# A change to a kernel

A Trainium2 kernel in raw Bass. Each change is traced through the code before it is run; then its result is given, and at the end why.

## The inputs

From the reference program:

~~~python
D_MODEL = 1024
BATCH = 1
SEQ = 1024
DEPTH = 2
CHUNK = 64
Q_BLOCK = 128
RMS_EPS = 1e-6
N_BUCKETS = 32
MAX_DISTANCE = 128
A_HEADS = 4
A_HEAD_DIM = 64
A_V_DIM = 2 * A_HEAD_DIM
A_WIDTH = A_HEADS * A_V_DIM
B_HEADS = 8
B_HEAD_DIM = 64
B_WIDTH = B_HEADS * B_HEAD_DIM
IDX_HEADS = 8
IDX_DIM = 64
TOPK_MAX = 256
BIAS_HEADS = A_HEADS + B_HEADS
L0_WIDTH = A_WIDTH + B_WIDTH
L0_SIZES = (A_HEADS * 2 * A_HEAD_DIM, A_HEADS * 2 * A_HEAD_DIM, A_WIDTH,
            B_WIDTH, B_HEAD_DIM, B_HEAD_DIM,
            IDX_HEADS * IDX_DIM, IDX_DIM, IDX_HEADS,
            L0_WIDTH)
L0_COLS = sum(L0_SIZES)
C_HEADS = 16
C_NOPE = 64
C_ROPE = 32
C_V = 64
Q_LORA = 384
KV_LORA = 256
C_WIDTH = C_HEADS * C_V
ROPE_THETA = 10000.0
L1_SIZES = (Q_LORA, KV_LORA, C_ROPE, C_WIDTH)
L1_COLS = sum(L1_SIZES)
N_EVEN = (DEPTH + 1) // 2
N_ODD = DEPTH // 2
DEPTH_2 = 1
HEAD_DIM = 64
MIX_WIDTH = D_MODEL
ATTN_WIDTH = MIX_WIDTH // 2
FOURIER_WIDTH = MIX_WIDTH - ATTN_WIDTH
Q_PER_KV = 4
def setup_inputs(seed=0):
    out = dict(first_inputs(seed))
    for name, value in second_inputs(seed + 1).items():
        if name != "x":
            out[name + "_2"] = value
    return out
def setup_inputs(seed=0):
    import zlib
    import numpy as np
    out = dict(_drawn_inputs(seed))
    spreads = {}
    factors = {'e_norm': 3.543,
     'e_lam_k1': 5.14,
     'e_lam_q2': 5.408,
     'e_subln': 7.591,
     'o_norm': 8.0,
     'o_q_norm': 8.0,
     'o_kv_norm': 8.0,
     'final_norm': 2.769,
     'rel_bias_2': 4.604,
     'b_ada_2': 3.554,
     'norm_mix_g_2': 8.0,
     'norm_ffn_g_2': 8.0,
     'b_fourier_2': 8.0,
     'q_norm_g_2': 8.0,
     'k_norm_g_2': 8.0,
     'sink_2': 8.0}
    for name, (base, spread) in spreads.items():
        noise = np.random.default_rng([zlib.crc32(name.encode()), seed]).standard_normal(out[name].shape)
        drawn = base * np.exp(spread * noise) if base else spread * noise
        out[name] = __import__('jax').numpy.asarray(drawn.astype(out[name].dtype))
    for name, factor in factors.items():
        out[name] = (out[name] * factor).astype(out[name].dtype)
    return out
~~~

## The kernel

This version passes the check below. Parts that the changes do not touch are left out, as marked.

~~~python
import math
from contextlib import ExitStack
import numpy as np
import concourse.bass as bass
from concourse import mybir
F32 = mybir.dt.float32
F32R = mybir.dt.float32r
I32 = mybir.dt.int32
U32 = mybir.dt.uint32
ALU = mybir.AluOpType
ACT = mybir.ActivationFunctionType
AX = mybir.AxisListType
P = 128
SEQ = 1024
D = 1024
# ... lines 16 to 18 left out
NEG = -1.0e30
TAKEN = -3.0e38
CHUNK = 64
TOPK = 256
A_HEADS, A_DIM, A_V = 4, 64, 128
B_HEADS, B_DIM = 8, 64
# ... lines 25 to 28 left out
W_HEADS, W_KV, W_DIM = 8, 2, 64
# ... lines 30 to 36 left out
    def sb(self, name, shape, dtype=F32):
        return self.scope.enter_context(self.nc.sbuf_tensor(name, shape, dtype))
# ... lines 39 to 73 left out
        self.link = Chain(k, "tb_chain")
# ... lines 75 to 90 left out
        nc, link, ps, rows_ = self.nc, self.link, self.t.ps, self.t.bias_rows
        link.eng = e
# ... lines 93 to 97 left out
        nc, link = self.nc, self.link
# ... lines 99 to 108 left out
        nc, link, neg = self.nc, self.link, self.t.neglam
# ... lines 110 to 114 left out
    def __init__(self, k, tag, t, src, gain, hT, ndim=D, keep=None, banks=range(4), xbuf=None, junk=None):
        self.nc, self.t, self.src, self.gain, self.hT, self.ndim = k.nc, t, src, gain, hT, ndim
# ... lines 117 to 134 left out
        self.link = Chain(k, f"{tag}_chain")
# ... lines 136 to 158 left out
        for _ in self.dve_steps(e):
            pass
    def dve_steps(self, e):
        nc, link, stat = self.nc, self.link, self.stat
        link.eng = e
# ... lines 164 to 190 left out
class SummedNorm:
# ... lines 192 to 204 left out
        self.link = Chain(k, f"{tag}_chain")
# ... lines 206 to 214 left out
    def act_roots(self, e):
        e.wait_ge(self.eps_set, 1)
        self.nc.scalar.activation(self.warm[:], self.eps[:], ACT.Sqrt)
        for i in range(2 if self.twice else 1):
            e.wait_ge(self.sums, i + 1)
            self.nc.scalar.activation(self.stat[:, 0, :], self.stat[:, 2, :] if i else self.t.sums[:, 0, 0:NB], ACT.Sqrt,
                                      bias=self.eps[:], scale=1.0 / D).then_inc(self.root, 1)
    def dve_roots(self, e):
        V, link, t, stat = self.nc.vector, self.link, self.t, self.stat
        link.eng = e
        V.memset(self.eps[:], EPS).then_inc(self.eps_set, 1)
        first, second = t.sums[:, 0, 0:NB], t.sums[:, 1, 0:NB]
        part = lambda i, at: t.sums[:, i, at:at + 1]
# ... lines 228 to 279 left out
    def dve_low(self, e, b):
        high, low = (x[:, :, b * P:(b + 1) * P] for x in self.split)
        e.wait_ge(self.highs, b + 1)
        self.nc.vector.tensor_tensor(low, self.whole[b % 2], high.bitcast(F32), ALU.subtract).then_inc(self.done, 1)
# ... lines 284 to 320 left out
class Strip:
    def __init__(self, kind, n, loads, put, slot=None, tile=None, of=None):
        self.kind, self.n, self.loads, self.put, self.slot, self.tile, self.of = kind, n, loads, put, slot, tile, of
        self.wide = -(-n // P)
        self.groups = {"T": 2 * self.wide, "K": NB, "X": 2}[kind]
    def at(self, j):
        return divmod(j, self.wide) if self.kind == "T" else (j,)
    def needs(self, j):
        return j + 1 if self.kind == "K" else (self.at(j)[0] + 1) * NB // 2
class Projection:
    def __init__(self, k, tag, t, hT, kc, strips, wbuf, banks, norm=None, sequence=None):
        self.k, self.t, self.hT, self.kc, self.strips, self.w, self.banks = k, t, hT, kc, strips, wbuf, banks
# ... lines 333 to 336 left out
        self.sequence = sequence or [(i, j) for i, s in enumerate(strips) for j in range(s.groups)]
        self.turn = {item: g for g, item in enumerate(self.sequence)}
        self.slot = [i % 2 if s.slot is None else s.slot for i, s in enumerate(strips)]
        self.end = [1 + max(self.turn[i, j] for j in range(s.groups)) for i, s in enumerate(strips)]
# ... lines 341 to 352 left out
    def sp(self, e, after=(), before=None):
# ... lines 354 to 381 left out
    def pe_group(self, e, i, j):
        nc, hT = self.k.nc, self.hT
# ... lines 384 to 398 left out
        for c in range(self.kc):
            if s.kind == "T":
                half, col = s.at(j)
                m = min(P, s.n - col * P)
                last = nc.tensor.matmul(self.t.ps[0:m, bank, :], w[:, c, col * P:col * P + m],
                                        hT[:, c, half * 512:(half + 1) * 512],
                                        start=c == 0, stop=c == self.kc - 1)
            else:
                last = nc.tensor.matmul(self.t.ps[:, bank, 0:s.n], hT[:, c, j * P:(j + 1) * P],
# ... lines 408 to 423 left out
class SplitProjection(Projection):
    def __init__(self, k, tag, t, strips, wide, raw, banks, norm, high_at, sequence=None):
        high = [k.sb(f"{tag}_wh{i}", [P, KD, n], F32R) for i, n in enumerate(wide)]
        Projection.__init__(self, k, tag, t, None, KD, strips, high, banks, norm, sequence)
        self.raw, self.high_at = raw, high_at
        self.low = [k.sb(f"{tag}_wl{i}", [P, KD, n], F32R) for i, n in enumerate(wide)]
# ... lines 430 to 434 left out
        n, (_, ap) = self.strips[i].n, self.strips[i].loads[0]
# ... lines 436 to 465 left out
    def dve_low_half(self, e, i, half):
        n, slot = self.strips[i].n, self.slot[i]
        part = slice(half * KD // 2, (half + 1) * KD // 2)
        e.wait_ge(self.highs, 2 * i + half + 1)
        self.k.nc.vector.tensor_tensor(self.low[slot][:, part, 0:n], self.raw[half][:, :, 0:n],
# ... lines 471 to 497 left out
    def pe_group(self, e, i, j):
# ... lines 499 to 503 left out
        for c in range(KD):
            if c % (KD // 2) == 0:
                e.wait_ge(self.lows, 2 * i + c // (KD // 2) + 1)
            if s.kind == "T":
                half, col = s.at(j)
                out, wide, tokens = self.t.ps[:, bank, :], slice(col * P, col * P + P), slice(half * 512, (half + 1) * 512)
            else:
                out, wide, tokens = self.t.ps[:, bank, 0:s.n], slice(0, s.n), slice(j * P, (j + 1) * P)
            wh, wl = self.w[slot][:, c, wide], self.low[slot][:, c, wide]
# ... lines 513 to 537 left out
class GateTurnedSpill:
# ... lines 539 to 553 left out
    def store(self, e, strip):
        for n in range(strip * NB, strip * NB + NB):
            c, half = strip * 4 + n % 4, n % NB // 4
            e.wait_ge(self.ready, n + 1)
            e.dma_start(self.gateT_d[4 * half:4 * half + 4, :, c, :].rearrange("j p n -> p j n"),
                        self.tile[n % 2].rearrange("p (j n) -> p j n", n=P)).then_inc(self.stored[n % 2], 16)
    def wait_stored(self, e):
        for i in range(2):
            e.wait_ge(self.stored[i], 16 * NB)
class Map:
    def __init__(self, lhsT, rhs, width, adds, sink=None, stage=None):
        self.lhsT, self.rhs, self.width, self.adds, self.sink, self.stage = lhsT, rhs, width, adds, sink, stage
class Pair:
    def __init__(self, block, maps, values, chunk=None, joined=False, out=None, after=None):
        self.block, self.maps, self.values, self.chunk, self.joined = block, maps, values, chunk, joined
        self.out, self.after = out, after
        self.width = maps[0].width
        self.nk = self.width // P
        self.groups = [(c, min(4, self.nk - c)) for c in range(0, self.nk, 4)]
        self.sides = (0,) if joined else (0, 1)
class Turn:
    def __init__(self, n, engine, moved, slot, used):
        self.n, self.bank, self.engine, self.moved, self.slot, self.used = n, 4 + n % 2, engine, moved, slot, used
class PairAttention:
    def __init__(self, k, tag, t, pairs, scale, tiled, lhs_out, w_out, w_in, gate_in, add_end, q_ready=None, mover=None,
                 gate=None, aside=None, heads=0, gain=None, gained=None, tiles={}, sums=None, rows=None):
        self.k, self.t, self.pairs, self.scale, self.tiled = k, t, pairs, scale, tiled
        self.lhs_out, self.w_out, self.w_in, self.gate_in, self.add_end = lhs_out, w_out, w_in, gate_in, add_end
        self.q_ready, self.gate, self.aside, self.heads, self.gain, self.gained = q_ready, gate, aside, heads, gain, gained
# ... lines 583 to 585 left out
        sb, sem = k.sb, k.sem
        width = max(u.width for u in pairs)
        self.p = tiles.get("p") or [sb(f"{tag}_p{i}", [P, width]) for i in range(4)]
# ... lines 589 to 606 left out
        self.link = Chain(k, f"{tag}_dve_chain")
# ... lines 608 to 610 left out
        for u, pair in enumerate(pairs):
            for g in range(len(pair.groups)):
# ... lines 613 to 618 left out
            if heads and u % self.per == heads + 2:
                moved["dve"] += 1
                before = [x.used for x in self.turns.values() if x.n == n - 4]
                self.turns[u, "mix"] = Turn(n, "dve", moved["dve"], None, before[0])
                n += 1
            if rows and u >= 2 * self.per and u % self.per == rows.TURN:
                for i in range(2):
                    moved["act"] += 1
                    before = [x.used for x in self.turns.values() if x.n == n - 4]
                    self.turns[u, "row", i] = Turn(n, "act", moved["act"], None, before[0])
                    n += 1
            elif rows and u >= 2 * self.per and u % self.per == rows.TURN + 1:
                moved["act"] += 1
                before = [x.used for x in self.turns.values() if x.n == n - 4]
# ... lines 633 to 641 left out
    def S(self, u, side):
        if self.pairs[u].width > 512:
            return self.t.ps[:, 2 * side:2 * side + 2, :].rearrange("p b n -> p (b n)")
        return self.t.ps[:, 2 * side + u % 2, :]
    def steps(self):
# ... lines 647 to 656 left out
    def pe_scores(self, e, *heads):
        nc = self.k.nc
        todo = []
        for u, side in heads:
# ... lines 661 to 663 left out
            older = u - 1 if pair.width > 512 or u and self.pairs[u - 1].width > 512 else u - 2
            if older >= 0:
                e.wait_ge(self.exped, 2 * older + side + 1)
            todo += [(c, side, u) for c in range(0, pair.width, 512)]
        for c, side, u in sorted(todo):
            pair = self.pairs[u]
            m, c1 = pair.maps[side], min(c + 512, pair.width)
            last = nc.tensor.matmul(self.S(u, side)[:, c:c1], m.lhsT, m.rhs[:, c:c1], start=True, stop=True)
            if c1 == pair.width:
                last.then_inc(self.scored_by[side], 1)
    def pe_turn(self, e, u, g):
        nc, pair = self.k.nc, self.pairs[u]
        c, n = pair.groups[g]
# ... lines 677 to 687 left out
    def pe_sum(self, e, u):
# ... lines 689 to 696 left out
        for g, (c, n) in enumerate(pair.groups):
# ... lines 698 to 700 left out
            for j in range(n):
                first, stop = c + j == 0, c + j == pair.nk - 1
                for side in pair.sides:
                    pT = self.pT[self.turns[u, g, side].slot][:, j * P:(j + 1) * P]
                    if pair.joined:
                        last = nc.tensor.matmul(self.t.ps[:, 6, 0:P], pT, pair.values(c + j, side), start=first, stop=stop)
                    else:
                        r = slice(64 * side, 64 * side + 64)
                        last = nc.tensor.matmul(self.t.ps[r, 6, 0:P], pair.values(c + j, side), pT, start=first, stop=stop)
# ... lines 710 to 731 left out
    def pe(self, e):
        for far, nxt, cur in self.steps():
            groups = len(self.pairs[cur].groups) if cur is not None else 0
            first = [(far, 0)] if far is not None else []
            second = [(nxt, 1)] if nxt is not None else []
            if self.tiled and far in (0, 1):
                first, second = ([(0, 0), (0, 1)], []) if far == 0 else ([(1, 0)], [])
            if self.heads:
                self.pe_scores(e, *second, *first)
            if groups:
                self.pe_turn(e, cur, 0)
            if not self.heads:
                self.pe_scores(e, *(second + first if self.tiled else second))
            if groups > 1:
# ... lines 746 to 751 left out
            if not self.tiled:
                self.pe_scores(e, *first)
# ... lines 754 to 770 left out
    def dve_move_mix(self, e, u):
# ... lines 772 to 779 left out
        self.k.nc.vector.scalar_tensor_tensor(flat(self.mixT[n % 2]), self.t.ps[:, x.bank, 0:self.heads * P], self.gain[:],
                                              flat(self.gate), ALU.mult, ALU.mult).then_inc(self.moved["dve"], 1)
    def move(self, e, engine, u, g):
        pair = self.pairs[u]
        n = pair.groups[g][1] * P
        for side in pair.sides:
# ... lines 786 to 789 left out
            if x.n >= 4:
                e.wait_ge(self.summed, self.in_order[x.n - 4].used)
# ... lines 792 to 796 left out
    def act_exp(self, e, u, side):
# ... lines 798 to 802 left out
        if m.sink is not None:
            nc.scalar.activation(self.stat[:, 4, s], m.sink, ACT.Exp, bias=self.stat[:, 1, s])
        nc.scalar.activation(self.p[2 * (u % 2) + side][:, 0:pair.width], self.S(u, side)[:, 0:pair.width], ACT.Exp,
                             bias=self.stat[:, 1, s], scale=self.scale,
# ... lines 807 to 816 left out
    def act(self, e):
        self.k.nc.scalar.activation(self.warm[:], self.t.ident[:, 0:1], ACT.Exp)
        for _, nxt, cur in self.steps():
# ... lines 820 to 823 left out
            if cur is not None:
                for g in range(len(self.pairs[cur].groups)):
# ... lines 826 to 841 left out
    def dve_top(self, e, u, side):
        nc, link, st, pair = self.k.nc, self.link, self.stat, self.pairs[u]
# ... lines 844 to 851 left out
        if m.adds[0][1] is None:
            c = m.adds[0][0]
            link(nc.vector.memset(S[0:CHUNK, c:c + CHUNK], NEG))
            link(nc.vector.reduce_max(top, S[:, 0:m.width], AX.X))
# ... lines 856 to 872 left out
    def dve_norm(self, e, u, side):
        nc, link, st, pair = self.k.nc, self.link, self.stat, self.pairs[u]
        v = 2 * u + side
        s, p = slice(v % 8, v % 8 + 1), self.p[2 * (u % 2) + side][:, 0:pair.width]
        if pair.joined:
            if side == 0:
                return
            s0, p0 = slice((v - 1) % 8, (v - 1) % 8 + 1), self.p[2 * (u % 2)][:, 0:pair.width]
# ... lines 881 to 895 left out
    def dve_out(self, e, u):
        nc, pair = self.k.nc, self.pairs[u]
        n = u // self.per
        if self.gate is not None and u % (self.per // 2) == 0 and not pair.joined:
# ... lines 900 to 914 left out
        if self.gate is not None:
            self.link(nc.vector.tensor_tensor(r, self.t.ps[:, 6, P:2 * P], self.gate[:, pair.chunk, :], ALU.mult))
# ... lines 917 to 919 left out
    def dve(self, e):
        self.link.eng = e
        for far, nxt, cur in self.steps():
            if cur is not None:
                for g in range(len(self.pairs[cur].groups)):
# ... lines 925 to 939 left out
    def load_gate(self, e, n, half, gateT_d):
# ... lines 941 to 946 left out
        e.dma_start(self.gate[:, c, :], gateT_d[self.order[n], :, c, :]).then_inc(self.gate_in[half], 16)
# ... lines 948 to 951 left out
    def store(self, e, n, dst):
        b = self.order[n]
        e.wait_ge(self.y_done, n + 1)
        e.dma_start(dst[b * P:(b + 1) * P, :], self.y[n % len(self.y)][:]).then_inc(self.y_stored[n % 2], 16)
# ... lines 956 to 982 left out
        self.link = Chain(k, "r_gain_chain")
# ... lines 984 to 991 left out
        self.link.eng = e
# ... lines 993 to 1066 left out
    def square(self, e, b, part=slice(0, D), col=None):
# ... lines 1068 to 1094 left out
        self.nc.scalar.activation(*self.moved(NB - 1, 2, 0), ACT.Copy).then_inc(self.act_moved, 1)
        self.square(e, NB - 1, slice(0, 512))
        e.wait_ge(*at.ended(1))
        self.square(e, NB - 1, slice(512, D), NB)
    def dve_end(self, e):
        e.wait_ge(self.turned, 4)
        self.nc.vector.tensor_copy(*self.moved(NB - 1, 3, 1)).then_inc(self.dve_moved, 1)
def offset_bias(tensor_ap, heads, first, n):
# ... lines 1103 to 1108 stand in the diff
    SEL_AT[_b] = _at
    _at += (_b + 1) * P
SEL_LEN = _at
def layer0(k, a, t):
    with ExitStack() as persist:
        k.scope = persist
        t.bias_rows = k.sb("bias_rows", [40, REL_LEN])
        qaT = k.sb("qaT", [P, A_HEADS, SEQ])
        kaT = k.sb("kaT", [P, A_HEADS, SEQ])
        va = k.sb("va", [P, NB, A_HEADS * A_V])
        qbT = k.sb("qbT", [P, B_HEADS // 2, SEQ])
        kb = k.sb("kb", [P, 1, SEQ])
        vw = k.sb("vw", [P, NB, B_DIM + 8])
        sel = k.sb("sel", [P, SEL_LEN])
        bias = k.sb("l0_bias", [P, A_HEADS + B_HEADS, 2 * P])
# ... lines 1124 to 1131 stand in the diff
    w = [k.sb(f"l0_w{i}", [P, KD, n]) for i, n in enumerate((512, 512, 72))]
    qiT = k.sb("qiT", [P, 4, SEQ])
    ki = k.sb("ki", [P, 1, SEQ])
    W = a["e_w_in"][0]
    col = lambda c, n: W[:, c:c + n]
    relu = [k.sb(f"l0_relu{i}", [P, SEQ]) for i in range(2)]
    best = k.sb("l0_best", [P, 8])
    gate = GateTurnedSpill(k, "l0", t.gateT_d)
    tables = Tables(k, a, t, gate.tile[0][0:32, :], gate.tile[1][0:8, :])
    norm = Norm(k, "n0", t, a["x"][0], a["e_norm_col"], hT,
                xbuf=[bias[:, 4 * i:4 * i + 4, :].rearrange("p h n -> p (h n)") for i in range(3)])
    last_sel = sel[:, SEL_AT[NB - 1]:SEL_AT[NB - 1] + SEQ]
    KI, QI, VA, WI, KB, VB, QA, KA, QB, G0, G1 = range(11)
    strips = [
        Strip("T", 72, [(0, col(2688, 72))], put_twice(nc, ki, 8, last_sel), 2),
        Strip("T", 512, [(0, col(2176, 512))], put_T(nc, qiT), 0),
        Strip("K", 512, [(0, col(1024, 512))], put_K(nc, va), 1),
        Strip("X", 8, [], put_turned(nc, vw, 64, 72), 2, last_sel, KI),
        Strip("T", P, [(0, col(2048, P))], put_twice(nc, kb, 64, norm.junk), 0),
        Strip("X", 64, [], put_turned(nc, vw, 0, 64), 2, norm.junk, KB),
        Strip("T", 512, [(0, col(0, 512))], put_T(nc, qaT), 1),
        Strip("T", 512, [(0, col(512, 512))], put_T(nc, kaT), 0),
        Strip("T", 512, [(0, col(1536, 512))], put_T(nc, qbT), 1),
        Strip("T", 512, [(0, col(2760, 512))], gate.put(0), 0),
        Strip("T", 512, [(0, col(3272, 512))], gate.put(1), 1),
    ]
    logits, cut, used = k.sem("l0_logits"), k.sem("l0_relu"), k.sem("l0_relu_used")
# ... lines 1159 to 1168 stand in the diff
    wide = lambda n: (work[n][0] + 1) * P
# ... lines 1170 to 1179 stand in the diff
        sequence.append(("logits", n))
    sequence += [("group", g) for g in groups]
    pr = Projection(k, "l0", t, hT, KD, strips, w, range(4, 8), norm, [x for what, x in sequence if what == "group"])
    with ExitStack() as s:
        block = s.enter_context(nc.Block())
        @block.sync
        def _(e):
# ... lines 1187 to 1192 left out
            pr.load(e, KI)
            norm.load(e, 3)
            pr.load(e, QI)
            for b in range(4, NB):
                norm.load(e, b)
            tables.load_lambda(e)
            for i in (KB, QA, KA, QB, G0, G1):
                pr.load(e, i)
# ... lines 1201 to 1215 stand in the diff
        @block.tensor
        def _(e):
            tables.pe(e)
            for what, n in sequence:
                if what == "norm":
                    norm.pe(e, n)
                    continue
# ... lines 1223 to 1229 left out
                b, h = work[n]
                if n:
                    e.wait_ge(cut, n)
                else:
                    e.wait_ge(norm.moved, NB * norm.NG)
                    e.wait_ge(pr.put, pr.turn[QI, 3] + 1)
                if (b, h) == (NB // 2, 0):
                    e.wait_ge(pr.put, pr.turn[QI, 7] + 1)
                width = (b + 1) * P
                for c in range(0, width, 512):
                    c1 = min(c + 512, width)
                    for d in range(2):
# ... lines 1242 to 1244 left out
                        if c1 == width:
                            last.then_inc(logits, 1)
        @block.scalar
        def _(e):
            norm.act(e, 0)
            norm.act(e, 1)
            for what, n in sequence:
# ... lines 1252 to 1255 left out
                if what == "group":
                    if n == (KI, 1):
# ... lines 1258 to 1260 left out
                e.wait_ge(logits, n + 1)
                if n >= 2:
                    e.wait_ge(used, n - 1)
                width = (work[n][0] + 1) * P
                nc.scalar.activation(relu[n % 2][:, 0:width],
                                     t.ps[:, 2 * (n % 2):2 * (n % 2) + 2, :].rearrange("p b n -> p (b n)")[:, 0:width],
                                     ACT.Relu).then_inc(cut, 1)
# ... lines 1268 to 1274 stand in the diff
                score = sel[:, SEL_AT[b]:SEL_AT[b] + width]
# ... lines 1276 to 1309 stand in the diff
        wo = k.sb("l0_wo", [P, KD, D])
        xb = [k.sb(f"l0_xb{i}", [P, D]) for i in range(2)]
        gT = k.sb("l0_gT", [P, KD, P])
        subln = k.sb("l0_subln", [P, 1])
        sq = k.sb("l0_sq", [P, A_V])
        ms = k.sb("l0_ms", [P, 4, A_HEADS])
        w_in, gain_in = k.sem("l0_wo_in"), k.sem("l0_subln_in")
        x_in = k.sems("l0_x_in", 2)
# ... lines 1318 to 1320 left out
        def near(h, b):
            return (0, bias[:, h, P:2 * P]) if b == 0 else ((b - 1) * P, bias[:, h, :])
# ... lines 1323 to 1337 left out
            def link(ins):
                nonlocal ops
                ops += 1
                ins.then_inc(done, 1)
                e.wait_ge(done, ops)
# ... lines 1343 to 1351 left out
        for n, b in enumerate(order):
# ... lines 1353 to 1355 left out
            for h in range(A_HEADS):
                maps = [Map(qaT[r, h, q], kaT[r, h, 0:w], w, [near(h, b)]) for r in halves]
                pairs.append(Pair(b, maps, lambda c, _, h=h: va[:, c, h * A_V:(h + 1) * A_V], joined=True,
                                  out=(n % 2, slice(h * A_V, (h + 1) * A_V)), after=lambda e, n=n, h=h: squares(e, n, h)))
            for c in range(B_HEADS // 2):
                maps = []
                for i, r in enumerate(halves):
                    adds = [near(A_HEADS + 2 * c + i, b)]
                    if b in SEL_AT:
                        adds.append((0, sel[:, SEL_AT[b]:SEL_AT[b] + w]))
                    maps.append(Map(qbT[r, c, q], kb[r, 0, 0:w], w, adds))
                pairs.append(Pair(b, maps, lambda j, _: vw[:, j, 0:B_DIM], A_HEADS + c))
        def add_end(e, n, y):
            e.wait_ge(x_in[n % 2], 16 * (n // 2 + 1))
            return nc.gpsimd.tensor_tensor(y[:], y[:], xb[n % 2][:], ALU.add)
        at = PairAttention(k, "a0", t, pairs, A_DIM ** -0.5, True, lambda n, b, c: at.mixT[n % 2][:, c, :], wo,
                           (w_in, 16), g_in, add_end, gate=gT, heads=A_HEADS, gain=subln, gained=gained,
                           sums=RowSums(k, "l0", t, [k.sb("l0_junk", [P, D])[:]]))
        block = scope.enter_context(nc.Block())
# ... lines 1375 to 1380 stand in the diff
            for n, b in enumerate(order):
                if n >= 2:
                    e.wait_ge(at.y_done, n - 1)
                e.dma_start(xb[n % 2][:], a["x"][0][b * P:(b + 1) * P, :]).then_inc(x_in[n % 2], 16)
                if n + 1 < NB:
                    for half in range(2):
                        at.load_gate(e, n + 1, half, t.gateT_d)
                if n:
                    at.store(e, n - 1, t.x1_d)
# ... lines 1390 to 1410 left out
def layer1(k, a, t, before):
    nc = k.nc
    KQ, KK = Q_LORA // P, KV_LORA // P
    with ExitStack() as persist:
# ... lines 1415 to 1421 left out
        with ExitStack() as proj:
            k.scope = proj
            gate = layer1_project(k, a, t, proj, lat, qlT, klT, raw, wkv, wkv_in, before)
# ... lines 1425 to 1431 left out
        return layer1_attend(k, a, t, kT, v, order, gate, q_in, q_stored, *rooms)
def layer1_project(k, a, t, scope, lat, qlT, klT, raw, wkv, wkv_in, before):
    nc = k.nc
    k.scope = scope
    hT = [k.sb(f"l1_hT{part}", [P, KD, SEQ], F32R) for part in "hl"]
# ... lines 1437 to 1440 left out
    norm = SummedNorm(k, "n1", t, t.x1_d, a["o_norm_col"], hT, whole, xbuf, before.order[NB - 1])
    flat = [x.rearrange("p c n -> p (c n)") for x in norm.whole]
    gate = GateTurnedSpill(k, "l1", t.gateT_d, [flat[0][:, 0:512], flat[0][:, 512:1024]])
# ... lines 1444 to 1446 left out
    pr = SplitProjection(k, "l1", t, [
        Strip("K", nl // 2, [(0, W[:, 0:nl // 2])], put_K(nc, lat, 0, nl // 2)),
        Strip("K", nl // 2, [(0, W[:, nl // 2:nl])], put_K(nc, lat, nl // 2, nl)),
        Strip("T", 512, [(0, W[:, nl:nl + 512])], gate.put(0)),
        Strip("T", 512, [(0, W[:, nl + 512:nl + 1024])], gate.put(1)),
    ], (512, 512), raw, range(4, 8), norm, {(4,): 1, (1, 3): G0, (G0, 1): G1})
    with ExitStack() as s:
        block = s.enter_context(nc.Block())
        @block.sync
        def _(e):
# ... lines 1457 to 1459 left out
            gate.store(e, 0)
# ... lines 1461 to 1465 left out
            gate.store(e, 1)
# ... lines 1467 to 1502 left out
    return gate
# ... lines 1504 to 1520 left out
        link = Chain(k, "l1_rot_chain")
# ... lines 1522 to 1635 left out
class Modulation:
    PARTS = 16
    BANK, COL = 6, 256
    def __init__(self, k, a, t):
        self.nc, self.t, self.W, self.bias = k.nc, t, a["w_ada_2"][0], a["b_ada_2_col"]
        self.n = 6 * D // self.PARTS
        self.steps = self.PARTS * KD // 2
# ... lines 1643 to 1656 left out
        part, c = i // 4, i % 4 * 2
        e.dma_start(self.w[i % 2][:], rows(self.W[c * P:(c + 2) * P, part * self.n:(part + 1) * self.n])).then_inc(self.w_in[i % 2], 16)
    def load_c(self, e):
        e.dma_start(self.c[:], self.c_dram).then_inc(self.c_in, 16)
        e.dma_start(self.b_col[:], self.bias).then_inc(self.b_in, 16)
# ... lines 1662 to 1666 left out
    def step(self, e, i):
        pool, part = self.nc.gpsimd, i // 4
# ... lines 1669 to 1682 left out
        if i + 2 < self.steps:
# ... lines 1684 to 1699 left out
def layer1_attend(k, a, t, kT, v, order, gate, q_in, q_stored, room, room1, room2, room3, room4):
    nc = k.nc
    with ExitStack() as scope:
# ... lines 1703 to 1713 left out
        for n, b in enumerate(order):
            w = (b + 1) * P
            for c in range(C_HEADS // 2):
                maps = [Map(qT[n % 2][:, h, :], kT[:, h, 0:w], w, [(w - CHUNK, None)]) for h in (2 * c, 2 * c + 1)]
# ... lines 1718 to 1722 left out
        weight = [u.nk + 2 * (u.block != order[0]) for u in pairs]
        due = [sum(weight[:u + 1]) * (ada.PARTS + 1) / sum(weight) - 0.9 for u in range(len(pairs))]
# ... lines 1725 to 1735 left out
        at = PairAttention(k, "a1", t, pairs, C_DIM ** -0.5, False, lambda n, b, c: at.mixT[n % 2][:, c, :], wo,
                           (w_in, 16), g_in, add_end, q_ready, gate=gT, aside=sum_ada, sums=sums, tiles=dict(
# ... lines 1738 to 1743 left out
        def _(e):
# ... lines 1745 to 1756 left out
            def store(n):
                e.wait_ge(sums.weighted, n + 1 if n < NB - 1 else NB + 1)
                e.dma_start(t.x2_d[order[n] * P:(order[n] + 1) * P, :], x(n)).then_inc(at.y_stored[n % 2], 16)
            ada.load_c(e)
            gate.wait_stored(e)
# ... lines 1762 to 1768 left out
            for n in range(NB):
                if n + 1 < NB:
                    load_q(n + 1)
                if n >= 2:
                    store(n - 2)
# ... lines 1774 to 1778 left out
            store(NB - 2)
            store(NB - 1)
# ... lines 1781 to 1794 left out
        def _(e):
            ada.start(e)
            first = [ada.steps * sum(b + 5 for b in order[:n]) // sum(b + 5 for b in order) for n in range(NB + 1)]
            for n in range(NB):
                for i in range(first[n], first[n + 1]):
# ... lines 1800 to 1803 left out
class ModulationRows:
# ... lines 1805 to 1814 left out
    def store(self, e):
        e.wait_ge(self.moved, 1)
        e.dma_start(self.t.mod_d.rearrange("(j p) -> j p", p=P), self.m_row[:]).then_inc(self.out, 16)
    def stored(self, e):
        e.wait_ge(self.out, 16)
def mixing(k, a, t, ufT, qtok, gain, before):
    with ExitStack() as persist:
# ... lines 1822 to 1834 left out
        bias = k.sb("w_bias", [P, W_HEADS, 3 * P])
# ... lines 1836 to 1839 left out
        def load_window(e):
            e.dma_start(bias[:, :, :], offset_bias(t.rel2_d, range(8), P, 3 * P)).then_inc(b_in, 16)
# ... lines 1842 to 1847 left out
        return keep, window_attend(k, a, t, yfT, qT, kk, v, keep, bias, wo, g1, sink, w_in, b_in, router)
def mixing_project(k, a, t, scope, before, ufT, qtok, v, qT, kk, raw, bd, small, bcol):
    nc, ps = k.nc, t.ps
    ktok = k.sb("m_k", [P, NB, W_KV * W_DIM])
    hT = [k.sb(f"m_hT{part}", [P, KD, SEQ], F32R) for part in "hl"]
    norm = SummedNorm(k, "nm", t, t.x2_d, a["norm_mix_g_2_col"], hT,
# ... lines 1854 to 1880 left out
    link = Chain(k, "f_chain")
# ... lines 1882 to 1893 left out
    def _(e):
        total.store(e)
# ... lines 1896 to 1957 left out
        link.eng = e
# ... lines 1959 to 1993 left out
def fourier_stage(k, a, t, ufT, yfT, bd, bcol, load_next, router):
    nc, ps = k.nc, t.ps
    PAIRS, QUARTER = 4, SEQ // 4
    with ExitStack() as scope:
# ... lines 1998 to 2048 left out
        def _(e):
# ... lines 2050 to 2054 left out
            def move_y(p):
                for rs in range(2):
                    g = 2 * p + rs
                    e.wait_ge(ymade, g + 1)
                    nc.scalar.activation(yfT[:, p, :].rearrange("p (m r) -> p r m", r=4)[:, 2 * rs:2 * rs + 2, :],
                                         ps[:, 4 + g % 4, :].rearrange("p (r m) -> p r m", r=2), ACT.Identity,
                                         bias=bcol[:, p:p + 1]).then_inc(ymoved, 1)
# ... lines 2062 to 2066 left out
def window_attend(k, a, t, yfT, qT, kk, v, keep, bias, wo, g1, sink, w_in, b_in, router):
    nc = k.nc
    with ExitStack() as scope:
# ... lines 2070 to 2074 left out
        for b in range(NB):
# ... lines 2076 to 2078 left out
            for c in range(W_HEADS // 2):
                kv = 2 * c // (W_HEADS // W_KV)
                maps = []
                for i, h in enumerate((2 * c, 2 * c + 1)):
                    r = slice(64 * i, 64 * i + 64)
                    maps.append(Map(qT[r, c, b * P:(b + 1) * P], kk[r, kv, k0 * P:k1 * P], w,
                                    [(0, bias[:, h, off:off + w])], sink=sink[:, h:h + 1]))
# ... lines 2086 to 2101 left out
        def _(e):
            for b in range(NB):
# ... lines 2104 to 2106 left out
                if b:
                    at.store(e, b - 1, t.out)
# ... lines 2109 to 2146 left out
        weights = ExpertWeights(k, a)
# ... lines 2148 to 2156 left out
class ExpertWeights:
    SLOTS, RAWS = 3, 4
    HK = KD // 2
    GATE, UP, DOWN = range(3)
    def __init__(self, k, a):
# ... lines 2162 to 2170 left out
        self.used = k.sem("x_w_used")
# ... lines 2172 to 2186 left out
    def high(self, e, n):
        if n < self.N:
            i = n % self.SLOTS
            e.wait_ge(self.w_in[n % self.RAWS], 16 * (n // self.RAWS + 1))
            if n >= self.SLOTS:
                e.wait_ge(self.used, n - self.SLOTS + 1)
            self.nc.scalar.activation(self.w[i][0][:].rearrange("p k n -> p (k n)"),
                                      self.raw[n % self.RAWS].rearrange("p k n -> p (k n)"), ACT.Copy).then_inc(self.high_made, 1)
    def low(self, e, n, engine=None):
        if n < self.N:
            i = n % self.SLOTS
            e.wait_ge(self.high_made, n + 1)
            high, rest = (x[:].rearrange("p k n -> p (k n)") for x in self.w[i])
            (engine or self.nc.vector).tensor_tensor(rest, self.raw[n % self.RAWS].rearrange("p k n -> p (k n)"), high.bitcast(F32),
                                                     ALU.subtract).then_inc(self.split, 1)
def router_stage(k, a, t, keep, at, gate_w, token, weights, gather):
    nc, ps = k.nc, t.ps
    E, HALF = EXPERTS, NB // 2
    with ExitStack() as scope:
# ... lines 2206 to 2218 left out
        sub, ex, soft, turned, chosen, listed, told = (k.sem(f"c_{n}") for n in ("sub", "exp", "soft", "turned", "chosen", "listed", "told"))
        link = Chain(k, "r_chain")
# ... lines 2221 to 2231 left out
        def _(e):
# ... lines 2233 to 2235 left out
            for n in range(weights.SLOTS):
                weights.low(e, n, nc.gpsimd)
# ... lines 2238 to 2241 left out
        def _(e):
# ... lines 2243 to 2246 left out
            e.wait_ge(chosen, 1)
# ... lines 2248 to 2253 left out
        def _(e):
            e.wait_ge(summed, 1)
            nc.scalar.activation(stat[:, 0, :], t.sums[:, 1, 0:NB], ACT.Sqrt, bias=eps[:], scale=1.0 / D).then_inc(root, 1)
# ... lines 2257 to 2263 left out
            for n in range(weights.SLOTS):
                weights.high(e, n)
        @block.vector
        def _(e):
# ... lines 2268 to 2284 left out
            for i in range(CAP // 8):
# ... lines 2286 to 2288 left out
                link(nc.vector.match_replace(affT[:], val[:, c], affT[:], TAKEN))
            nc.vector.tensor_copy(flip[0:E, 1, :], idx[0:E, :])
            nc.vector.tensor_copy(flip[32:48, 0, :], val[32:48, ::-1])
            nc.vector.tensor_copy(flip[32:48, 1, :], idx[32:48, ::-1]).then_inc(chosen, 1)
            e.wait_ge(listed, 1)
            first, first_at = (ps[:, 3, i * E:(i + 1) * E] for i in range(2))
            second, second_at = (other[:, i * E:(i + 1) * E] for i in range(2))
            link(nc.vector.tensor_copy(other[:], ps[:, 1, 0:2 * E]))
            nc.vector.tensor_tensor(gate_w[:], first, second, ALU.max)
            nc.vector.tensor_tensor(later[:, 0, :], second, first, ALU.is_gt)
# ... lines 2299 to 2301 left out
def expert_stage(k, a, t, gate_w, token, gain, weights, room, gather, gathered):
# ... lines 2303 to 2305 left out
    w_used, w_split = weights.used, weights.split
    done = lambda x, m: weights.at(x, m) + 2
    LAST = EXPERTS - 1
    with ExitStack() as scope:
# ... lines 2310 to 2313 left out
        hT = [k.sb(f"x_hT{part}", [P, KD, P], F32R) for part in "hl"]
# ... lines 2315 to 2362 left out
        def _(e):
# ... lines 2364 to 2381 left out
            def chunk(x, lhs, m, bank, i, c):
                n = weights.at(x, m) + i
                high, low = w[n % SLOTS]
                for j, (l, r) in enumerate(((lhs[0], high), (lhs[0], low), (lhs[1], high))):
# ... lines 2386 to 2390 left out
            def gate(x, between=None):
# ... lines 2392 to 2411 left out
            def down(x):
                if x:
                    e.wait_ge(yready, x)
                for i in range(2):
                    e.wait_ge(w_split, weights.at(x, DOWN) + i + 1)
                    e.wait_ge(hsplit, 2 * x + i + 1)
                    for c in range(HK):
                        chunk(x, hT, DOWN, 6, i, c)
# ... lines 2420 to 2423 left out
            def last_down():
                n = weights.at(LAST, DOWN)
                e.wait_ge(silu, LAST + 1)
                for half in range(2):
                    cols = slice(half * 512, (half + 1) * 512)
                    for i in range(2):
                        e.wait_ge(w_split, n + i + 1)
                        e.wait_ge(hsplit, 2 * LAST + i + 1)
                        high, low = w[(n + i) % SLOTS]
                        for c in range(HK):
                            for j, (l, r) in enumerate(((last_hT[0], high), (last_hT[0], low), (last_hT[1], high))):
# ... lines 2435 to 2438 left out
            gate(0)
            for x in range(LAST):
                up(x)
                gate(x + 1, x)
# ... lines 2443 to 2447 left out
        def _(e):
            def rows_x(x):
                if x < EXPERTS:
                    e.wait_ge(xready, x + 1)
                    for c in range(KD):
                        e.wait_ge(xturn, 2 * x + c // 4 + 1)
                        last = nc.scalar.activation(xf[:, c, :], ps[:, 4 + c // 4, (c % 4) * P:(c % 4 + 1) * P], ACT.Identity,
                                                    scale=gain[:, c:c + 1], bias=t.mod[:, 3 * KD + c:3 * KD + c + 1])
# ... lines 2456 to 2466 left out
            for c in range(HK):
                e.wait_ge(xturn, 1)
                last = nc.scalar.activation(xf[:, c, :], ps[:, 4, c * P:(c + 1) * P], ACT.Identity, scale=gain[:, c:c + 1],
                                            bias=t.mod[:, 3 * KD + c:3 * KD + c + 1])
# ... lines 2471 to 2473 left out
            e.wait_ge(xsecond, 1)
            nc.scalar.activation(flat(xT[0][0][:, HK:KD, :]), flat(xf[:, HK:KD, :]), ACT.Copy).then_inc(xhigh, 1)
            weights.high(e, 3)
            weights.high(e, 4)
            first_of_h(0)
            def high_h(x, dst):
                for i in range(2):
# ... lines 2481 to 2489 stand in the diff
                high_h(x, hT)
                weights.high(e, 6 * x + 7)
                weights.high(e, 6 * x + 8)
                first_of_h(x + 1)
                weights.high(e, 6 * x + 9)
                rows_x(x + 2)
                weights.high(e, 6 * x + 10)
            high_h(LAST, last_hT)
            weights.high(e, weights.N - 1)
        @block.vector
        def _(e):
# ... lines 2501 to 2515 left out
            for n in range(SLOTS, 5):
                weights.low(e, n)
# ... lines 2518 to 2526 left out
                                            ALU.subtract).then_inc(hsplit, 1)
            def result(x):
                e.wait_ge(w_used, done(x, DOWN))
                if x:
                    e.wait_ge(scattered, 16 * x)
                else:
                    e.wait_ge(small, 16)
# ... lines 2534 to 2542 stand in the diff
                weights.low(e, 6 * x + 7)
                weights.low(e, 6 * x + 8)
                if x < LAST - 1:
                    weights.low(e, 6 * x + 9)
                    result(x)
                    low_x(x + 2)
                    weights.low(e, 6 * x + 10)
            result_h(LAST)
            weights.low(e, weights.N - 3)
            weights.low(e, weights.N - 2)
            low_h(LAST, last_hT)
            weights.low(e, weights.N - 1)
# ... lines 2555 to 2581 left out
def constants():
# ... lines 2583 to 2589 left out
    c["c_band"] = np.tile(np.where(n <= 128, 0.0, NEG).astype(np.float32), (8, 1))
# ... lines 2591 to 2637 left out
~~~

## The check

Each version is built for the chip and then run in the instruction-level simulator with its race detector on. The run must end, and the outputs must be finite and agree with the reference within bounds. A version can fail by a data race, a semaphore race, a deadlock, NaN or inf, wrong values, a read of memory that it has not written, or a refusal by the build. The simulator fills memory that was never written with NaN and refuses most reads of bytes that still belong to an earlier tile.

## Change 1, to the kernel above

~~~diff
--- before.py
+++ after.py
@@ -1103,6 +1103,7 @@
     return bass.AP(tensor_ap.tensor, heads[0] * P * REL_LEN + REL_ZERO - first,
                    [[REL_LEN - 1, P], [P * REL_LEN, len(heads)], [1, n]])
 SEL_BLOCKS = range(TOPK // P, NB)
+SMALL = TOPK // P
 SEL_AT = {}
 _at = 0
 for _b in SEL_BLOCKS:
@@ -1124,8 +1125,8 @@
         with ExitStack() as proj:
             k.scope = proj
             hT = k.sb("l0_hT", [P, KD, SEQ])
-            layer0_project(k, a, t, proj, hT, qaT, kaT, va, qbT, kb, vw, sel, bias)
-        return layer0_attend(k, a, t, qaT, kaT, va, qbT, kb, vw, sel, bias)
+            gate = layer0_project(k, a, t, proj, hT, qaT, kaT, va, qbT, kb, vw, sel, bias)
+        return layer0_attend(k, a, t, qaT, kaT, va, qbT, kb, vw, sel, bias, gate)
 def layer0_project(k, a, t, scope, hT, qaT, kaT, va, qbT, kb, vw, sel, bias):
     nc = k.nc
     k.scope = scope
@@ -1159,10 +1160,11 @@
     b_in, rel_out = k.sem("l0_bias_in"), k.sems("l0_rel_out", 2)
     link = Chain(k, "l0_dve")
     work = [(b, h) for b in SEL_BLOCKS for h in range(8)]
+    minus = k.sb("l0_minus", [P, 8])
     sequence = [("norm", 0), ("group", (VA, 0)), ("norm", 1), ("group", (VA, 1)), ("norm", 2), ("norm", 3), ("group", (KI, 0)),
                 ("norm", 4), ("group", (QI, 0)), ("norm", 5), ("norm", 6), ("group", (QI, 1)), ("norm", 7), ("group", (QI, 2)),
                 ("group", (WI, 0)), ("group", (QI, 3))]
-    first = [(KI, 1), (QI, 4), (QI, 5), (QI, 6), (QI, 7), (WI, 1)]
+    first = [(KI, 1), (QI, 4), (WI, 1), (QI, 5), (QI, 6), (QI, 7)]
     groups = first + [(VA, j) for j in range(2, NB)] + [(KB, 0), (KB, 1), (VB, 0), (VB, 1)]
     groups += [(i, j) for i in (QA, KA, QB, G0, G1) for j in range(strips[i].groups)]
     cost = lambda i: {"T": KD * 512, "K": KD * 512, "X": 256}[strips[i].kind]
@@ -1170,10 +1172,10 @@
     made = chosen = 0
     for n in range(len(work)):
         if n >= 8:
-            chosen += 2.5 * 2 * (wide(n - 8) + 200) + 0.7 * wide(n)
+            chosen += (2.5 if work[n - 8][0] == SMALL else 5.0) * (wide(n - 8) + 200) + 0.7 * wide(n)
         if n % 2 == 0:
             while groups and (made + cost(groups[0][0]) < chosen - 2400
-                              or n >= 16 and any(g in groups for g in first[:2 + (n - 16) // 2])):
+                              or n >= 16 and any(g in groups for g in first[:3 + (n - 16) // 2])):
                 sequence.append(("group", groups.pop(0)))
                 made += cost(sequence[-1][1][0])
             made += wide(n)
@@ -1201,15 +1203,14 @@
             e.wait_ge(rel_out[0], 16)
             e.wait_ge(norm.turned, NB * norm.NG)
             e.dma_start(bias[:, :, :], offset_bias(t.rel1_d, range(12), P, 2 * P)).then_inc(b_in, 16)
+            gate.store(e, 0)
+            gate.store(e, 1)
         @block.gpsimd
         def _(e):
             e.wait_ge(tables.ready, 2)
             e.wait_ge(pr.made, pr.turn[KA, 0] + 1)
             e.dma_start(t.rel1_d, t.bias_rows[0:12, :].unsqueeze(1).broadcast_to([12, P, REL_LEN])).then_inc(rel_out[0], 16)
             e.dma_start(t.rel2_d, t.bias_rows[32:40, :].unsqueeze(1).broadcast_to([8, P, REL_LEN])).then_inc(rel_out[1], 16)
-            gate.store(e, 0)
-            gate.store(e, 1)
-            gate.wait_stored(e)
             e.wait_ge(b_in, 16)
             nc.gpsimd.memset(bias[0:CHUNK, :, P + CHUNK:2 * P], NEG)
             e.wait_ge(rel_out[1], 16)
@@ -1268,7 +1269,9 @@
         @block.vector
         def _(e):
             link.eng = e
-            ROUNDS = TOPK // 8
+            ROUNDS = lambda b: (P if b == SMALL else TOPK) // 8
+            def weight(b, h):
+                return minus[:, h:h + 1] if b == SMALL else vw[:, b, 64 + h:65 + h]
             def add_head(n):
                 b, h = work[n]
                 width = (b + 1) * P
@@ -1276,34 +1279,40 @@
                 e.wait_ge(cut, n + 1)
                 if h == 0:
                     e.wait_ge(pr.put, pr.turn[WI, b // 4] + 1)
-                    nc.vector.tensor_scalar(score, relu[n % 2][:, 0:width], vw[:, b, 64:65], None, ALU.mult).then_inc(used, 1)
+                    if b == SMALL:
+                        link(nc.vector.tensor_scalar(minus[:], vw[:, b, 64:72], -1.0, None, ALU.mult))
+                    nc.vector.tensor_scalar(score, relu[n % 2][:, 0:width], weight(b, 0), None, ALU.mult).then_inc(used, 1)
                 else:
                     e.wait_ge(used, n)
-                    nc.vector.scalar_tensor_tensor(score, relu[n % 2][:, 0:width], vw[:, b, 64 + h:65 + h], score,
+                    nc.vector.scalar_tensor_tensor(score, relu[n % 2][:, 0:width], weight(b, h), score,
                                                    ALU.mult, ALU.add).then_inc(used, 1)
             def top_k(b, rounds):
                 width = (b + 1) * P
                 score = sel[:, SEL_AT[b]:SEL_AT[b] + width]
+                few = b == SMALL
                 if rounds[0] == 0:
                     e.wait_ge(used, 8 * (SEL_BLOCKS.index(b) + 1))
-                    link(nc.vector.memset(score[0:64, width - CHUNK:width], NEG))
+                    link(nc.vector.memset(score[0:64, width - CHUNK:width], -NEG if few else NEG))
+                line = score[:, ::-1] if few else score
                 for _ in rounds:
-                    link(nc.vector.max(best[:], score))
-                    link(nc.vector.match_replace(score, best[:], score, TAKEN))
-                if rounds[-1] == ROUNDS - 1:
-                    link(nc.vector.tensor_scalar(score, score, TAKEN / 2, NEG, ALU.is_gt, ALU.mult))
+                    link(nc.vector.max(best[:], line))
+                    link(nc.vector.match_replace(line, best[:], line, TAKEN))
+                if rounds[-1] == ROUNDS(b) - 1:
+                    link(nc.vector.tensor_scalar(score, score, TAKEN / 2, NEG, ALU.is_lt if few else ALU.is_gt, ALU.mult))
             tables.dve_rows(e)
             norm.dve(e)
             tables.dve_dots(e)
             for n in range(len(work)):
                 if n >= 8:
                     part = n % 8
-                    top_k(work[n - 8][0], range(part * ROUNDS // 8, (part + 1) * ROUNDS // 8))
+                    b = work[n - 8][0]
+                    top_k(b, range(part * ROUNDS(b) // 8, (part + 1) * ROUNDS(b) // 8))
                 add_head(n)
                 if n == 16:
                     tables.dve_lambda(e)
-            top_k(SEL_BLOCKS[-1], range(ROUNDS))
-def layer0_attend(k, a, t, qaT, kaT, va, qbT, kb, vw, sel, bias):
+            top_k(SEL_BLOCKS[-1], range(ROUNDS(SEL_BLOCKS[-1])))
+    return gate
+def layer0_attend(k, a, t, qaT, kaT, va, qbT, kb, vw, sel, bias, gate):
     nc = k.nc
     with ExitStack() as scope:
         k.scope = scope
@@ -1375,6 +1384,7 @@
         @block.sync
         def _(e):
             e.dma_start(subln[:], a["e_subln"][0].unsqueeze(1), allow_slow_non_contiguous=True).then_inc(gain_in, 16)
+            gate.wait_stored(e)
             for half in range(2):
                 at.load_gate(e, 0, half, t.gateT_d)
             e.dma_start(wo[:], rows(a["e_w_o"][0])).then_inc(w_in, 16)
@@ -2481,9 +2491,9 @@
                     e.wait_ge(hturn, 2 * x + i + 1)
                     nc.scalar.activation(flat(dst[0][:, 4 * i:4 * i + 4, :]), ps[:, 2 + i, :], ACT.Copy).then_inc(hhigh, 1)
             for x in range(LAST):
+                weights.high(e, 6 * x + 5)
                 if x == 0:
                     rows_x(1)
-                weights.high(e, 6 * x + 5)
                 weights.high(e, 6 * x + 6)
                 if x:
                     e.wait_ge(w_used, done(x - 1, DOWN))
@@ -2534,9 +2544,9 @@
                 nc.vector.scalar_tensor_tensor(yo[:], ps[:, 6:8, :].rearrange("p a n -> p (a n)"), gate_w[:, x:x + 1], g2[:],
                                                ALU.mult, ALU.mult).then_inc(yready, 1)
             for x in range(LAST):
+                weights.low(e, 6 * x + 5)
                 if x == 0:
                     low_x(1)
-                weights.low(e, 6 * x + 5)
                 result_h(x)
                 weights.low(e, 6 * x + 6)
                 low_h(x, hT)
~~~

### Trace

1. The diff, in order.
- `SMALL = TOPK // P` = 2.
- `layer0_project` returns `gate`, and `layer0_attend` takes it.
- New SBUF tile `l0_minus` [P, 8].
- `first` puts (WI, 1) third, ahead of (QI, 5), (QI, 6) and (QI, 7).
- The `chosen` estimate for block 2 uses 2.5 in place of 5.0, and the forced prefix grows from 2 to 3 at n = 16.
- `gate.store` moves from gpsimd to sync, and `gate.wait_stored` moves to the sync queue of the attention block.
- Selection for block 2 uses negated weights, a reversed view, 16 rounds and `is_lt`.
- In the expert stage, `weights.high`/`weights.low` of 6x+5 go before `rows_x(1)`/`low_x(1)`.

2. `gate.store` on sync. Could sync block itself? Its stores follow the bias DMA, which waits for `rel_out[0]`. That increment comes from a gpsimd DMA gated by `pr.turn[KA, 0] + 1`. KA precedes G0 and G1 in `groups`, and the loads of G0 and G1 are issued earlier on sync. The stores then wait for `ready` 1 to 16. No cycle arises here. Each of the two `stored` semaphores reaches 8 * 16 = 128 = `16 * NB`.

3. Removed `wait_stored` on gpsimd. Who now orders the reads of `gateT_d`? Sync runs `gate.wait_stored(e)` before `at.load_gate(e, 0, half, t.gateT_d)` on the same queue, and the full increments mean that the data landed, as the Trainium skill's DMA page states. The last two stores may still read `gate.tile` when the attention block begins. Tiles written there after `wo` or `gT` arrive are ordered behind the wait. Whether an earlier written tile overlaps `gate.tile` depends on allocations left out, so this stays an unconfirmed possibility.

4. Selection for block 2. Width is 384 and 256 entries are to be kept, so 128 must be removed: 16 rounds of 8. `weight(b, h)` reads `minus`, which the linked `tensor_scalar` writes at h == 0 after the WI wait, so all eight columns exist before use. The scores are negated, and the masked chunk is set to +1e30 on rows 0 to 63, so those 64 entries are removed first. `match_replace` puts -3e38 in the removed places. `is_lt` against -1.5e38 gives 1 there, times `NEG` gives -1e30; the others give 0. Parts are `range(part * 2, part * 2 + 2)`, the last ending at 15 = ROUNDS - 1, so the final step fires. The reversed view keeps the same bytes and its ties go to the later index. This closes.

5. The sequence of groups, run by hand. With D = 1024 and P = 128, KD = 8, so a T group costs 8 * 512 = 4096 and an X group 256. `work` has blocks 2 to 7 with eight heads each, so (4, 0) is n = 16. `made += wide(n)` runs for even n only.
For n = 8 to 15 `chosen` grows by 2.5 * (384 + 200) + 0.7 * 512 = 1460 + 358.4 = 1818.4.
- n = 8: limit 1818.4 - 2400 is negative, so nothing is emitted. `made` becomes 4 * 384 + 512 = 2048.
- n = 10: `chosen` 5455.2, limit 3055.2; 2048 + 4096 is too much. `made` becomes 2560.
- n = 12: `chosen` 9092, limit 6692; 2560 + 4096 = 6656 is below it, so (KI, 1) is emitted. `made` becomes 6656, then 7168.
- n = 14: `chosen` 12728.8, limit 10328.8; 7168 + 4096 = 11264 is too much. `made` becomes 7680.
- n = 16: `chosen` is 14547.2 + 5 * (512 + 200) + 0.7 * 640 = 18555.2, limit 16155.2. (QI, 4) makes 11776, (WI, 1) 12032, (QI, 5) 16128, still below the limit. (QI, 6) would make 20224, which is not. The forced prefix `first[:3]` is (KI, 1), (QI, 4), (WI, 1), all emitted already, so the loop stops.
Logits 16 is appended with (QI, 6) and (QI, 7) still in `groups`.

6. Does anything on PE need (QI, 7) by then? The unchanged tensor code reads `if (b, h) == (NB // 2, 0):` followed by `e.wait_ge(pr.put, pr.turn[QI, 7] + 1)`. NB = 8, so this is (4, 0), n = 16. Eight groups stand in the opening list: VA 0, VA 1, KI 0, QI 0, QI 1, QI 2, WI 0, QI 3. With KI 1, QI 4, WI 1 and QI 5, twelve are issued before logits 16. `turn[QI, 6]` is therefore 12 and `turn[QI, 7]` is 13, so the wait asks for 14.

7. Can `pr.put` reach 14 otherwise? The other waits treat `put` as one count per group in turn order, `turn + 1`. PE produces each group while walking the same `sequence`, and groups 12 and 13 come after logits 16 on its queue. At most 12 can be put. PE waits for work that it has itself not issued.

8. The old version as a control. There `chosen` grew by 5 * 584 + 358.4 = 3278.4 for eight steps, 26227.2, plus 4008 at n = 16: 30235.2, limit 27835.2. `made` with five T groups is 3584 + 20480 = 24064, below the limit, so KI 1 and QI 4 to 7 all stood before logits 16. The old wait was satisfiable; the halved estimate removes that margin.

9. The consequences downstream: scalar waits for `logits` 17, vector waits for `cut` 17, and later groups never come, so sync's later loads and gpsimd's wait on KA stall too. No other engine can increment `pr.put` past the groups that PE made.

10. Expert stage. Both engines now take weight 6x+5 before the row work. At x = 0, `weights.high` of 5 waits for `used` >= 5 - 3 + 1 = 3, that is weights 0 to 2 consumed by PE, while `rows_x(1)` follows it. Parts of PE's order there are left out, so this place does not decide.

11. Ranking: the wait for 14 against at most 12 holds on every schedule and lies in layer 0, ahead of the attention block's possible overlap and of the expert stage. The forecast is a hang at logits 16.

Verdict before the run: it deadlocks (chance of passing: 4 in 100).

### Result

The version deadlocked.

~~~text
DeadlockException: Deadlock detected!
simulate(): machine quiescent with 21 timeline(s) still parked — deadlock:
  Core 0: ACT waits for PE, PE waits for ACT.
  The program has branches, so an instruction said to be still to come may never run.
  Core 0: ACT is stuck at I-1127 (EventSemaphore, just before kernel.py:1266): l0_logits (Sem121) is 16 and must be >= 17. PE I-370 (Matmult, kernel.py:1244) would add 1, but comes 2 instructions after I-368, where PE is stuck; 31 more instructions would add to it.
  Core 0: PE is stuck at I-368 (Matmult, kernel.py:1244): l0_put (Sem132) is 12 and must be >= 14. ACT I-1133 (Activation, kernel.py:521) would add 1, but comes 4 instructions after I-1127, where ACT is stuck; 51 more instructions would add to it.
  Core 0: DVE is stuck at I-1592 (EventSemaphore, just before kernel.py:1284): l0_relu (Sem122) is 16 and must be >= 17. ACT I-1128 (Activation, kernel.py:1266) would add 1, but comes 1 instruction after I-1127, where ACT is stuck; 31 more instructions would add to it.
  Core 0: PL is stuck at I-129 (DMACopy, kernel.py:1212): l0_made (Sem131) is 12 and must be >= 33. PE I-382 (Matmult, kernel.py:403) would add 1, but comes 12 instructions after I-368, where PE is
~~~

## Trying a fix

Steps 5 to 7 found the fault. In the message, PE I-368 holds `l0_put` at 12 against 14, and ACT's `l0_logits` is 16 against 17. The repair makes each head of block 4 await only its own QI column group, which the grown `first` prefix guarantees.

~~~diff
--- before.py
+++ after.py
@@ -1235,6 +1235,6 @@
                     e.wait_ge(norm.moved, NB * norm.NG)
                     e.wait_ge(pr.put, pr.turn[QI, 3] + 1)
-                if (b, h) == (NB // 2, 0):
-                    e.wait_ge(pr.put, pr.turn[QI, 7] + 1)
+                if b == NB // 2:
+                    e.wait_ge(pr.put, pr.turn[QI, NB // 2 + h // 2] + 1)
                 width = (b + 1) * P
                 for c in range(0, width, 512):
~~~

Heads 0, 2, 4 and 6 of block 4 now ask for 10, 12, 13 and 14 puts; the sequence issues 12 groups before logits 16, 13 before 18 and 14 or more before 20. That two heads share one QI column group is likely, since the matmul lines are left out. A store still reading `gate.tile` in the attention block remains the main hidden risk, yet passing is likelier. Chance of passing: 83 in 100.

The patched version passed the check.

The run confirms that the narrower waits can be met and that the outputs agree with the reference; the patched version was not run on a chip. The patch cures the fault and gives up no part of the change. That two heads share one QI column group was inferred around left-out matmul lines; the passing values agree with it. The gate and expert moves passed only together with the rest.

## Why change 1 failed

The rule comes from the code: PE may wait on `pr.put` only for groups that stand earlier in its own queue, since nothing else can make them. The wait at block 4 asked for the last QI group at once, while the forced prefix adds the groups step by step. Before the change, the larger `chosen` estimate happened to emit all of them first.

A chip would hang too (not run): the wait cannot be met, and the Trainium skill's hang page names unsatisfiable waits as a cause.

The trace in hindsight. The trace's forecast was right, and steps 5 to 7 decided it; the control in step 8 also holds when recounted.

Step 3 left an overlap of `gate.tile` with attention tiles open, and step 10 left PE's order in the expert stage open; both rested on left-out lines. The patched version keeps both moves, so its pass closes them for the check, not for the chip. The message shows gpsimd stuck on `l0_made`, as step 9 expected; the printed part does not show sync's state.

To carry over. When a cost estimate places work in a static sequence, rerun the emission loop after changing the estimate, and check that each fixed wait in that queue asks only for items emitted before it.
